# A change to a kernel

A Trainium2 kernel in Tile. Each change is traced through the code before it is run; then its result is given, and at the end why.

## The inputs

From the reference program:

~~~python
D_MODEL = 1024
BATCH = 1
SEQ = 1024
DEPTH = 1
DEC_BATCH = 8
DEC_SEQ = 16
PAST_LEN = 1024
CHUNK = 64
SSD_HEADS = 8
SSD_HEAD_DIM = 64
D_SSD = SSD_HEADS * SSD_HEAD_DIM
SSD_GROUPS = 2
D_STATE = 64
SSD_CONV = 4
D_XBC = D_SSD + 2 * SSD_GROUPS * D_STATE
D_SSD_IN = D_SSD + D_XBC + SSD_HEADS
ATTN_HEADS = 8
KV_HEADS = 2
HEAD_DIM = 64
D_ATTN = ATTN_HEADS * HEAD_DIM
D_KV = KV_HEADS * HEAD_DIM
WINDOW = 128
WIN_CHUNKS = WINDOW // CHUNK
D_MIX = D_SSD + D_ATTN
D_IN = D_SSD_IN + D_ATTN + 2 * D_KV
D_FF = 2816
FFN_CONV = 3
EPS = 1e-6
kernel_name = 'hybrid_ssd_swa_streaming_encoder'
~~~

The reference program's inputs, by name, type and shape:

~~~text
x_prompt: float32 [1, 1024, 1024]
x_sample: float32 [8, 16, 1024]
c_prompt: float32 [1, 1024]
c_sample: float32 [8, 1024]
state_ssm: float32 [1, 8, 8, 64, 64]
cache_conv_ssd: float32 [1, 8, 3, 768]
cache_attn_k: float32 [1, 8, 128, 2, 64]
cache_attn_v: float32 [1, 8, 128, 2, 64]
cache_conv_ffn: float32 [1, 8, 2, 5632]
w_ada: float32 [1, 1024, 6144]
b_ada: float32 [1, 6144]
norm_mix: float32 [1, 1024]
w_in: float32 [1, 1024, 2056]
conv_ssd_w: float32 [1, 4, 768]
conv_ssd_b: float32 [1, 768]
dt_bias: float32 [1, 8]
a_log: float32 [1, 8]
d_skip: float32 [1, 8]
ssd_norm: float32 [1, 512]
q_norm: float32 [1, 64]
k_norm: float32 [1, 64]
sinks: float32 [1, 8]
w_out: float32 [1, 1024, 1024]
norm_ffn: float32 [1, 1024]
w_up: float32 [1, 1024, 5632]
conv_ffn_w: float32 [1, 3, 5632]
conv_ffn_b: float32 [1, 5632]
w_down: float32 [1, 2816, 1024]
~~~

## The kernel

This version passes the check below. Parts that the changes do not touch are left out, as marked.

~~~python
from contextlib import ExitStack
import concourse.bass as bass
import concourse.tile as tile
from concourse import mybir
F32 = mybir.dt.float32
F32R = mybir.dt.float32r
BF16 = mybir.dt.bfloat16
AF = mybir.ActivationFunctionType
ALU = mybir.AluOpType
AX = mybir.AxisListType
PSUM = bass.MemoryType.PSUM
DRAM = bass.MemoryType.DRAM
P = 128
NT = 1152
GN = 384
EPS = 1e-6
NF = 22
HT = 576
HC = 288
NE = 6
LA = 3
KD = 11
CST = dict(ident=128, triu=128, btriu=128, strict=128, bstrict=128, sbias=144, bmask=8, ones=32,
           sel=1, expo=24, bada=48, nm=8, nf=8, cw=30, dtb=8, alog=8, dsk=4, ssdn=4, qn=1, kn=1,
           sink=8, sinks=1)
CO = {}
# ... lines 27 to 30 left out
NCST = _o
GB, CB = 3, 4
def body(ctx, tc, d):
    nc = tc.nc
    V, S, G_, T = nc.vector, nc.scalar, nc.gpsimd, nc.tensor
    pool = lambda name, **k: ctx.enter_context(tc.tile_pool(name=name, **k))
    main = pool("main", bufs=1)
    dram = pool("dram", bufs=1, space=DRAM)
    pst, rt = ExitStack(), ExitStack()
    pp = pst.enter_context(tc.tile_pool(name="pp", bufs=4, space=PSUM))
    rp_ = rt.enter_context(tc.tile_pool(name="acts", bufs=1, side="right"))
    x1d = dram.tile([P, 8, NT], F32, name="x1d")
    gd = dram.tile([NF, P, NT], F32, name="gd")
    p1d = dram.tile([NE, P, HT], F32, name="p1d")
    c11d = dram.tile([NE, P, HT], F32, name="c11d")
    lows = {nm: dram.tile([n, P, w], F32, name="low_" + nm)
            for nm, n, w in (("kv", 2, 1056), ("q", 4, 1024), ("f", 10, 1024), ("o", 8, 1024))}
    def R():
        return (rp_.tile([P, 4, GN], F32R, name="Rh", tag="Rh", bufs=6),
                rp_.tile([P, 4, GN], F32R, name="Rl", tag="Rl", bufs=6))
    def rawt():
        return main.tile([P, 1056], F32, name="raw", tag="raw", bufs=5)
    def gps(nm="g"):
        return pp.tile([P, 512], F32, name=nm, tag="g", bufs=GB)
    def cps(nm="c"):
        return pp.tile([P, 512], F32, name=nm, tag="c", bufs=CB)
    def mps(nm="m"):
        return pp.tile([P, 512], F32, name=nm, tag="m", bufs=8 - GB - CB)
    sys_wp = ['q']
    def unit(src, n, k):
        raw = rawt()
        nc.sync.dma_start(out=raw[:, :n], in_=src)
        wh = main.tile([P, 1056], F32R, name="wh", tag="wh", bufs=3)
        wl = main.tile([P, 1056], F32R, name="wl", tag="wl", bufs=3)
        S.copy(wh[:, :n], raw[:, :n])
        nm, g, u = k
        keep = 1 if nm in ("kv", "q") else 0
        if nm in lows and g > keep:
# ... lines 69 to 72 left out
        if nm in lows and g == keep:
# ... lines 74 to 92 left out
    def W(key, ahead=2):
        upto = min(len(units), pos[key] + 1 + ahead)
        while state["n"] < upto:
            k, src, n = units[state["n"]]
            made[k] = unit(src, n, k)
            state["n"] += 1
        return made.pop(key)
    cst = main.tile([P, NCST], F32, name="cst")
    C = {k: cst[:, o:o + n] for k, (o, n) in CO.items()}
    ident = C["ident"]
    mod = main.tile([P, 48, 9], F32, name="mod")
    cs = main.tile([P, 8, 32], F32, name="cs")
    nc.sync.dma_start(out=cs, in_=d["cT"])
    S.activation(cs, cs, AF.Silu)
    A1 = main.tile([P, 8, 9], F32, name="A1")
    A2 = main.tile([P, 8, 9], F32, name="A2")
    sm = lambda shape, tag, bufs=2: main.tile(shape, F32, name=tag, tag=tag, bufs=bufs)
    LATE = {"z", "qT", "xs", "rs", "ss", "sq"}
    fr, lt = ExitStack(), ExitStack()
    lp = lt.enter_context(tc.tile_pool(name="late", bufs=1, side="right"))
    fp = fr.enter_context(tc.tile_pool(name="front", bufs=1))
    ft = lambda shape, tag, bufs=1, dt=F32: (lp if tag in LATE else fp).tile(shape, dt, name=tag, tag=tag, bufs=bufs)
# ... lines 115 to 118 left out
    rstd2 = main.tile([P, 3, 3], F32, name="rstd2")
# ... lines 120 to 122 left out
    def ada_mm(ps, c, k0, n):
        for kt in range(k0, k0 + n):
            raw = rawt()
            nc.sync.dma_start(out=raw[:, :1024], in_=d["w_ada"][c - 2, kt])
            for i in range(4):
                g = 32 * i
                T.matmul(ps[g:g + 32, :256], cs[:, kt, :], raw[:, i * 256:(i + 1) * 256],
                         start=kt == k0, stop=kt == k0 + n - 1, tile_position=(0, g))
    def ada_end(c, ms, ps):
        p2 = ps[:, 256:]
        for i in range(2):
            T.transpose(p2[:, i * P:(i + 1) * P], ms[:, i * P:(i + 1) * P], ident)
        v = p2.rearrange("p (i g r) -> p g i r", i=2, g=4)[:, :, :, 0:9]
        f0 = 8 * c
        V.tensor_tensor(mod[:, f0:f0 + 8, :].rearrange("p (g i) r -> p g i r", i=2), v,
                        C["bada"][:, f0:f0 + 8].rearrange("p (g i) -> p g i", i=2).unsqueeze(3)
                        .broadcast_to([P, 4, 2, 9]), op=ALU.add)
# ... lines 140 to 161 left out
    def ada_part(i):
        c, k = divmod(i, 4)
        ps = gps("ada")
        ada_mm(ps, c, 2 * k, 2)
        if k == 0:
            acc_ms[c] = ft([P, 256], "ms", 1)
            V.tensor_copy(acc_ms[c], ps[:, :256])
        else:
            V.tensor_tensor(acc_ms[c], acc_ms[c], ps[:, :256], op=ALU.add)
        if k == 3:
            ada_end(c, acc_ms[c], ps)
    def scale_rows(A, norm, c0, half):
        s0 = c0 * 4 + 4 * half
        V.scalar_tensor_tensor(A[:, 4 * half:4 * half + 4, :], mod[:, s0:s0 + 4, :], 1.0,
                               norm[:, 4 * half:4 * half + 4].unsqueeze(2).broadcast_to([P, 4, 9]),
                               op0=ALU.add, op1=ALU.mult)
    def sq_sum(ss, src, first, tag="sq", eng=G_):
        if first:
            S.activation(ss, src, AF.Square)
        else:
            sq = ft([P, GN], tag, 2 if tag == "sq" else 3)
            S.activation(sq, src, AF.Square)
            eng.tensor_tensor(ss, ss, sq, op=ALU.add)
    def rstd_of(ss, n, out):
        p2 = mps("rstd")
        for t in range(3):
            T.matmul(p2[:, t:t + 1], ss[:, t * P:(t + 1) * P], C["ones"][:, 0:1], start=True, stop=True)
        V.tensor_scalar(out, p2[:, 0:3], 1.0 / n, EPS, op0=ALU.mult, op1=ALU.add)
        G_.tensor_tensor(out, out, C["expo"][:, :3], op=ALU.pow)
    def replicate(rstd, copy=False):
        rp = mps("replicate")
        for t in range(3):
            T.matmul(rp[:, t * P:(t + 1) * P], rstd[:, t:t + 1].broadcast_to([P, P]), ident,
                     start=True, stop=True)
        if not copy:
            return rp
        rs = ft([P, GN], "rs", 1)
        S.copy(rs, rp[:, :GN])
        return rs
    def modulate(g, src, rstd, A, c0):
        h = [R(), R()]
        for _ in mod_steps(g, src, rstd, A, c0, h):
            pass
        return h
    def mod_steps(g, src, rstd, A, c0, h):
        rp = replicate(rstd, True)
        n = GN if g < 2 else 256
        B = mod[:, 4 * c0:4 * c0 + 8, :]
        for kt in range(8):
# ... lines 211 to 233 left out
            V.scalar_tensor_tensor(hl[:, :n], xs[:, :n], B[:, kt, 0:1], hh[:, :n].bitcast(F32),
                                   op0=ALU.add, op1=ALU.subtract)
            if g == 2 and kt % 4 == 3 and isinstance(src, list):
                eng = (V, G_)[kt // 4]
# ... lines 238 to 245 left out
                S.copy(hv[0][:, :, 256:], xa)
                eng.tensor_tensor(hv[1][:, :, 256:], xa, hv[0][:, :, 256:].bitcast(F32), op=ALU.subtract)
    def s0_stats(g, src=None):
        if src is None:
# ... lines 250 to 263 left out
        return r
    def traced():
        return nc.cur_bb.bb.instructions[-1]
    def mm3(ps, lh, ll, rh, rl, first, last):
        T.matmul(ps, lh, rh, start=first, stop=False)
        T.matmul(ps, ll, rh, start=False, stop=False)
        T.matmul(ps, lh, rl, start=False, stop=last)
    def xk(h, kt):
        a, b = h[kt // 4]
        return a[:, kt % 4, :], b[:, kt % 4, :]
    def gemm_fm(ps, w, h, first=0):
        wh, wl = w
        for i in range(8):
            kt = (i + first) % 8
            xh, xl = xk(h, kt)
            c = slice(kt * P, (kt + 1) * P)
            mm3(ps, wh[:, c], wl[:, c], xh, xl, i == 0, i == 7)
    dts = {}
    def half(grp):
        return slice(64 * grp, 64 * grp + 64)
    def kv_mm(g, h, ps, us, ws=None, ks=range(4)):
        for u in us:
            wh, wl = ws or W(("kv", g, u))
            for t in range(3):
                for k in ks:
                    kt = 4 * u + k
                    xh, xl = xk(h, kt)
                    ts = slice(t * P, (t + 1) * P)
                    cc = slice(264 * k, 264 * k + 264)
                    mm3(ps[t][:, :264], xh[:, ts], xl[:, ts], wh[:, cc], wl[:, cc], kt == 0, kt == 7)
    def s1_kv(g, ps):
# ... lines 295 to 308 left out
        V.tensor_tensor(kv_, kv_, ss.unsqueeze(3).broadcast_to([P, 3, 2, 64]), op=ALU.mult)
        pt = mps("s1_kv")
        for t in range(3):
            T.transpose(pt[:, t * P:(t + 1) * P], kn[:, t, :], ident)
        if g > 0:
            for w in KH + KL:
                G_.tensor_copy(w[:, 0:P], w[:, GN:512].bitcast(F32))
        for i in range(2):
            r, o = half(i), half(1 - i)
            S.activation(KH[i][r, P:], pt[r, :GN], AF.Copy, scale=C["kn"][r])
            V.scalar_tensor_tensor(KL[i][r, P:], pt[r, :GN], C["kn"][r], KH[i][r, P:].bitcast(F32),
                                   op0=ALU.mult, op1=ALU.subtract)
            G_.tensor_copy(KH[i][o, P:], KH[i][r, P:].bitcast(F32))
            G_.tensor_copy(KL[i][o, P:], KL[i][r, P:].bitcast(F32))
# ... lines 323 to 328 left out
    def s1_dt(g, dt, dta):
# ... lines 330 to 332 left out
        D = lambda tag: sm([P, 3, 8], tag, 1)
# ... lines 334 to 336 left out
        V.tensor_tensor(ab, ab, dt, op=ALU.min)
        S.activation(e, ab, AF.Exp)
        V.tensor_scalar(ab, e, 2.0, None, op0=ALU.add)
        V.reciprocal(ab, ab)
        V.tensor_tensor(e, e, ab, op=ALU.mult)
        V.tensor_tensor(s2, e, e, op=ALU.mult)
# ... lines 343 to 345 left out
        V.scalar_tensor_tensor(po, po, 1.0, e, op0=ALU.add, op1=ALU.mult)
        V.tensor_scalar(dt, dt, 0.0, None, op0=ALU.max)
        V.scalar_tensor_tensor(dt, po, 2.0, dt, op0=ALU.mult, op1=ALU.add)
        V.tensor_tensor(dta, dt, aneg.unsqueeze(1).broadcast_to([P, 3, 8]), op=ALU.mult)
# ... lines 350 to 354 left out
        for a, b, m1, m2 in parts:
            T.matmul(pa[:, a:b], C[m1], dtf[:, a:b], start=True, stop=True)
            T.matmul(pa[:, 32 + a:32 + b], C[m2], dtf[:, a:b], start=True, stop=True)
        V.tensor_copy(acs.rearrange("p a b -> p (a b)"), pa[:, 0:24])
        S.activation(de.rearrange("p a b -> p (a b)"), pa[:, 32:56], AF.Exp)
        dts[g] = (dt, dta, acs, de)
    def q_mm(g, h, ps, us, ws=None):
        for u in us:
            wh, wl = ws or W(("q", g, u))
            for t in range(3):
                for k in range(2):
                    kt = 2 * u + k
                    xh, xl = xk(h, kt)
                    ts = slice(t * P, (t + 1) * P)
                    cc = slice(512 * k, 512 * k + 512)
                    mm3(ps[t], xh[:, ts], xl[:, ts], wh[:, cc], wl[:, cc], kt == 0, kt == 7)
    def s1_q(g, ps):
        QQ = [ft([P, 4, GN], tag, dt=F32R) for tag in ("qT", "qU")]
        for t in range(3):
# ... lines 374 to 384 left out
            for j in range(4):
                T.transpose(pt[:, j * P:(j + 1) * P], qn[:, j * P:(j + 1) * P], ident)
            if g == 2 and t == 2:
                qs = ft([P, 512], "qn", 3)
# ... lines 389 to 393 left out
            for i in range(2):
                r, o = half(i), half(1 - i)
                qh, ql = (QQ[i][a, :, t * P:(t + 1) * P] for a in (r, o))
                S.activation(qh, pv[r], AF.Copy, scale=C["qn"][r])
                V.scalar_tensor_tensor(ql, pv[r], C["qn"][r], qh.bitcast(F32), op0=ALU.mult, op1=ALU.subtract)
        return QQ
    def conv(g, f, ps, xbc):
        n = GN if g < 2 else 256
        raw = ft([P, 411], "craw", 2)
# ... lines 403 to 438 left out
    NORM = (G_, V)
    def softmax_tail(negm, tot, sink, n):
        es = sm([P, n], f"es{n}")
        V.tensor_tensor(es, sink, negm, op=ALU.add)
        S.activation(es, es, AF.Exp)
        V.tensor_tensor(tot, tot, es, op=ALU.add)
        V.reciprocal(tot, tot)
        return tot
    def attn_a(g, t, grp, qT):
# ... lines 448 to 457 left out
        for hp in range(2):
            s = cps("attn_s")[:, :2 * nk].rearrange("p (h k) -> p h k", h=2)
            h0 = 4 * grp + 2 * hp
            for i in range(2):
                T.matmul(s[:, i, :], slope[:, h0 + i, :], dist[:, b0:], start=True, stop=False)
                T.matmul(s[:, i, :], qT[grp][:, 2 * hp + i, sl], KH[grp][:, w0:w0 + nk], start=False, stop=False)
                T.matmul(s[:, i, :], qT[grp][:, 2 * hp + i, sl], KL[grp][:, w0:w0 + nk], start=False, stop=True)
            hs = slice(2 * hp, 2 * hp + 2)
            V.tensor_reduce(negm[:, hs], s, axis=AX.X, op=ALU.max)
# ... lines 467 to 474 left out
    def attn_b(a):
        Pv, nkt, _ = a
        PT = ft([P, 2, 512], "PT", 2)
        for kt in range(nkt):
            pt = cps("attn_t")
            for h in range(4):
                T.transpose(pt[:, h * P:(h + 1) * P], Pv[:, h, kt * P:(kt + 1) * P], ident)
            if kt == 0:
                S.copy(PT[:, kt, :], pt)
            else:
                V.tensor_copy(PT[:, kt, :], pt)
        return PT
    def attn_c(t, a, PTs, mix):
        _, nkt, kt0 = a
        sl = slice(t * P, (t + 1) * P)
        o = cps("attn_o")
        for kt in range(nkt):
            for grp in range(2):
                T.matmul(o[64 * grp:64 * grp + 64, :], vT[:, kt0 + kt, 64 * grp:64 * grp + 64], PTs[grp][:, kt, :],
                         start=kt == 0, stop=kt == nkt - 1, tile_position=(0, 64 * grp))
        ov = o.rearrange("p (h q) -> p h q", h=4)
        S.copy(mix[0][:, :, sl], ov)
        V.tensor_tensor(mix[1][:, :, sl], ov, mix[0][:, :, sl].bitcast(F32), op=ALU.subtract)
    def attention(g, qT, mix):
        n = 3 if g < 2 else 2
        a, b = {}, {}
        def A(i):
            if i < 2 * n:
                a[i] = attn_a(g, i // 2, i % 2, qT)
# ... lines 504 to 513 left out
    def attn_sample(qT, mix):
# ... lines 515 to 529 left out
        for b0 in (0, 3, 6):
            nb = min(3, 8 - b0)
            s = cps("attn_sample")[:, :432].rearrange("p (b k) -> p b k", b=3)
            for b in range(b0, b0 + nb):
                for grp in range(2):
                    rows = slice(64 * grp, 64 * grp + 64)
                    T.matmul(s[rows, b - b0, :], qs[rows, 64 * b:64 * b + 64], kcv[rows, b, :],
                             start=True, stop=True, tile_position=(64 * grp, 64 * grp))
            V.scalar_tensor_tensor(Pv[:, b0:b0 + nb, :], s[:, :nb, :], 0.125,
                                   C["sbias"].unsqueeze(1).broadcast_to([P, nb, 144]), op0=ALU.mult, op1=ALU.add)
        negm = sm([P, 8], "negm8", 1)
        sums = sm([P, 8], "sums8", 1)
        V.tensor_reduce(negm, Pv, axis=AX.X, op=ALU.max)
# ... lines 543 to 546 left out
        V.tensor_tensor(Pv, Pv, rinv.unsqueeze(2).broadcast_to([P, 8, 144]), op=ALU.mult)
        PT = ft([P, 2, 512], "PT", 2)
        PTv = PT.rearrange("p a (b r) -> p (a b) r", b=4)
        for half in range(2):
            pt = cps("attn_sample")
            for b in range(4):
                T.transpose(pt[:, b * P:(b + 1) * P], Pv[:, 4 * half + b, 0:128], ident)
            S.copy(PT[:, half, :], pt)
        po = cps("attn_sample")
        Po = ft([P, P], "ys")
        V.tensor_copy(Po.rearrange("p (b k) -> p b k", b=8), Pv[:, :, 128:144])
        T.transpose(po[:, 0:128], Po, ident)
        Pm = ft([P, 2, 512], "PT", 2)
        Pmv = Pm.rearrange("p a (b r) -> p (a b) r", b=4)
# ... lines 561 to 564 left out
        for grp in range(2):
            rows = slice(64 * grp, 64 * grp + 64)
            T.matmul(ov[rows], vT[:, 8, rows], Pmv[:, :, rows], start=True, stop=False, tile_position=(0, 64 * grp))
        for b in range(8):
            for grp in range(2):
                rows = slice(64 * grp, 64 * grp + 64)
                T.matmul(ov[rows, b, :], vc[b // 4][:, b % 4, rows], PTv[:, b, rows], start=False, stop=b == 7,
                         tile_position=(0, 64 * grp))
        o4 = o.rearrange("p (b r q) -> p r b q", b=8, r=4)
        mh = mix[0][:, :, 256:384].rearrange("p r (b q) -> p r b q", b=8)
        ml = mix[1][:, :, 256:384].rearrange("p r (b q) -> p r b q", b=8)
        for r in range(4):
            S.copy(mh[:, r], o4[:, r])
            V.tensor_tensor(ml[:, r], o4[:, r], mh[:, r].bitcast(F32), op=ALU.subtract)
    def ssd_1(g, t, xbc):
        gi = 3 * g + t
# ... lines 581 to 584 left out
        BT, CT = xbc[:, 0, sl], xbc[:, 1, sl]
# ... lines 586 to 588 left out
        gt = cps("ssd_gt")
        T.matmul(gt[:, 0:256], BT, cz.rearrange("p a b -> p (a b)"), start=True, stop=True)
        T.transpose(gt[:, 256:384], BT, ident)
        GT = ft([P, 2, P], "GT", 1)
        V.tensor_tensor(GT, gt[:, :256].rearrange("p (a b) -> p a b", a=2),
# ... lines 594 to 599 left out
        for grp in range(2):
            rp = cps("ssd_rp")
            for h in range(4):
                T.matmul(rp[:, h * P:(h + 1) * P], dta[:, 4 * grp + h:4 * grp + h + 1].broadcast_to([P, P]), msk,
                         start=True, stop=True)
            L, E = L2[:, grp], E2[:, grp]
            for h in range(4):
                V.tensor_scalar(L[:, h, :], rp[:, h * P:(h + 1) * P], acs[:, 4 * grp + h:4 * grp + h + 1], 0.0,
                                op0=ALU.subtract, op1=ALU.min)
            S.activation(E.rearrange("p a b -> p (a b)"), rp, AF.Exp)
            S.activation(L, L, AF.Exp)
# ... lines 611 to 615 left out
        for j in range(4):
            T.transpose(px[:, j * P:(j + 1) * P], xbc[:, 2 + j, sl], ident)
        xdt = ft([P, 8, 64], "xdt", 1)
        xw = ft([P, 8, 64], "xw", 2)
        V.tensor_tensor(xdt, px.rearrange("p (h d) -> p h d", h=8), dt.unsqueeze(2).broadcast_to([P, 8, 64]), op=ALU.mult)
        G_.tensor_tensor(xw, xdt, de.unsqueeze(2).broadcast_to([P, 8, 64]), op=ALU.mult)
        return Bt, ce, L2, E2, xdt, xw
    def ssd_2(g, t, xbc, z, one):
# ... lines 624 to 627 left out
        if samp:
            h0 = []
            for hf in range(2):
                hb = ft([P, 2, 512], "PT", 2) if hf == 0 else ft([P, 1152], "P", 2)[:, :1024].rearrange("p (a b) -> p a b", a=2)
                nc.sync.dma_start(out=hb.rearrange("p a b -> p (a b)"), in_=d["h0A"][hf])
                h0.append(hb.rearrange("p a (b k) -> p (a b) k", b=2))
        y = cps("ssd_y")
        for j in range(4):
            grp = j // 2
            j0 = j * P
            for c in range(2):
                h = 2 * j + c
                T.matmul(y[half(c), j0:j0 + P], xdt[:, h, :], L2[:, grp, h % 4, :],
                         start=True, stop=gi in (0, 8), tile_position=(0, 64 * c))
            if 0 < gi < 8:
                for c in range(2):
                    h = 2 * j + c
                    T.matmul(y[half(c), j0:j0 + P], sz[:, grp, 64 * (h % 4):64 * (h % 4) + 64], ce[:, h % 4, :],
                             start=False, stop=True, tile_position=(0, 64 * c))
        if samp:
            y2 = cps("ssd_y").rearrange("p (a g t) -> p g a t", a=2, g=2)
            cz = CZ[gi % 2]
            for b in range(8):
                bs = slice(16 * b, 16 * b + 16)
                for a in range(2):
                    T.matmul(y2[:, :, a, bs], h0[b // 4][:, b % 4, P * a:P * a + P], cz[:, :, bs], start=True, stop=True)
            for c in range(2):
                V.tensor_tensor(ce.rearrange("p (g a) t -> p g a t", g=2)[half(c)], y2[half(c)],
                                E2[half(c), :, c::2, :], op=ALU.mult)
        else:
            ps = cps("ssd_st")
            for grp in range(2):
                T.matmul(ps[half(grp), :256], Bt[:, half(grp)], xw[:, 4 * grp:4 * grp + 4, :],
                         start=True, stop=True, tile_position=(0, 64 * grp))
            for grp in range(2):
                sv = sz[half(grp), grp, :].rearrange("p (h d) -> p h d", h=4)
# ... lines 664 to 677 left out
    def ssd_state(one):
        Bt, ce, L2, E2, xdt, xw, hBs = one
        for j in range(4):
# ... lines 681 to 685 left out
            ps = cps("ssd_st")
            T.matmul(ps, xw[:, 2 * j:2 * j + 2, :], Bm.rearrange("p a b -> p (a b)"), start=True, stop=True)
            hB = hBs[:, 512 * (j % 3):512 * (j % 3) + 512].rearrange("p (b n) -> p b n", b=8)
            if j == 3:
# ... lines 690 to 695 left out
    def ssd_3(g, t, z, mix):
# ... lines 697 to 702 left out
        p2 = cps("ssd_n")
        T.matmul(p2[:, 0:1], ys, C["ones"][:, 0:1], start=True, stop=True)
        r = sm([P, 1], "rstdy")
        V.tensor_scalar(r, p2[:, 0:1], 1.0 / 512, EPS, op0=ALU.mult, op1=ALU.add)
        G_.tensor_tensor(r, r, C["expo"][:, :1], op=ALU.pow)
        rp = cps("ssd_n")
        T.matmul(rp[:, 0:P], r.broadcast_to([P, P]), ident, start=True, stop=True)
        for j in range(4):
            V.scalar_tensor_tensor(z[:, j, sl], z[:, j, sl], C["ssdn"][:, j:j + 1], rp[:, 0:P], op0=ALU.mult, op1=ALU.mult)
        S.copy(mix[0][:, :, sl], zv)
        V.tensor_tensor(mix[1][:, :, sl], zv, mix[0][:, :, sl].bitcast(F32), op=ALU.subtract)
    def ssd(g, xbc, z):
        mix = R()
# ... lines 716 to 727 left out
        if g == 2:
            with tc.issue_after(traced()):
                ssd_state(one[2] + (hBs,))
        return mix
    def out_proj(g, mix, keep=None, hook=None, ha=None):
        n = GN if g < 2 else 256
        ss = ft([P, GN], "ss", 1) if g < 2 else ha.tile([P, GN], F32, name="ss2")
        for o in range(8):
# ... lines 736 to 742 left out
            V.scalar_tensor_tensor(y[:, :n], ps[:, :n], g1[:, 0:1], xs[:, :n], op0=ALU.mult, op1=ALU.add)
            ev = traced()
            if g == 2:
                tm = sm([P, P], "tm", 1)
# ... lines 747 to 786 left out
    KH = [ft([P, 512], f"kh{i}", dt=F32R) for i in range(2)]
    KL = [ft([P, 512], f"kl{i}", dt=F32R) for i in range(2)]
# ... lines 789 to 791 left out
    CZ = [ft([P, 2, P], f"cz{i}") for i in range(2)]
# ... lines 793 to 812 left out
            qps = [gps("s1_q") for _ in range(3)]
            q_mm(g, hs[g], qps, [0, 1, 2, 3])
        qT = s1_q(g, qps)
        s1_dt(g, *dtp)
        mixA[g] = R()
        attention(g, qT, mixA[g])
        if g == 0:
            hs[1] = modulate(1, d["xT"][1], s0_stats(1), A1, 0)
        if g == 1:
            out_proj(0, [mixS[0], mixA[0]])
            hs[2] = modulate(2, d["xT"][2], s0_stats(2), A1, 0)
        dat[g] = s1_f(g, hs[g])
    for hf in range(2):
        scale_rows(A2, C["nf"], 8, hf)
    mixS[2] = ssd(2, *dat[2])
    kept = lambda tag: [rp_.tile([P, 4, GN], F32, name="x1k", tag=tag, bufs=6) for _ in range(2)]
    x1k = [kept("Rl"), kept("Rh")]
    for i in range(2):
        nc.sync.dma_start(out=x1k[0][i], in_=x1d[:, 4 * i:4 * i + 4, 0:GN])
    def scaled(g):
        rs = replicate(rstd2[:, g, :], True)
        for kt in range(8):
            xs = x1k[g][kt // 4][:, kt % 4, :]
            V.scalar_tensor_tensor(xs, xs, A2[:, kt, 0:1], rs, op0=ALU.mult, op1=ALU.mult)
            yield kt
    todo = scaled(0)
    out_proj(1, [mixS[1], mixA[1]], x1k[1], lambda ev: next(todo, None))
    for _ in todo:
        pass
    fr.close()
    lp_, hs_, fx = ExitStack(), ExitStack(), ExitStack()
    ha = lp_.enter_context(tc.tile_pool(name="ha", bufs=1, reuse_waits="tile"))
    operand = lambda pl, nm: tuple(pl.tile([P, 4, HT], F32R, name=nm + c, tag=nm + c) for c in "hl")
    B11, B21 = operand(ha, "B11"), operand(ha, "B21")
    def quarter(nm, dt=F32):
        return ha.tile([P, 4, HT], dt, name=nm, tag="X", bufs=4)
    X11, X21, X12, X22 = (quarter("X" + n) for n in ("11", "21", "12", "22"))
    M2 = mod[:, 24:32, :]
    evs = {}
    def split(op, x, ks):
        S.copy(op[0][:, ks, :], x[:, ks, :])
        evs["ACT"] = traced()
        V.tensor_tensor(op[1][:, ks, :], x[:, ks, :], op[0][:, ks, :].bitcast(F32), op=ALU.subtract)
    def tsums(c):
        V.tensor_tensor(X12[:, :, c], X22[:, :, c], X12[:, :, c], op=ALU.subtract)
        V.tensor_tensor(X11[:, :, c], X11[:, :, c], X12[:, :, c], op=ALU.add)
    def tsum4(c):
        V.tensor_tensor(X21[:, :, c], X21[:, :, c], X11[:, :, c], op=ALU.subtract)
    def both():
        s1 = scaled(1)
        for kt in range(8):
            for g in range(2):
                if g == 1:
                    next(s1)
                xs = x1k[g][kt // 4][:, kt % 4, :]
                x1, x2 = ((X11, X12), (X21, X22))[kt // 4]
                parts = [(x1[:, kt % 4, 0:GN], xs)] if g == 0 else [
                    (x1[:, kt % 4, GN:HT], xs[:, 0:192]), (x2[:, kt % 4, 0:192], xs[:, 192:GN])]
                for o, x in parts:
                    S.activation(o, x, AF.Identity, bias=M2[:, kt, 0:1])
                if g == 1:
                    split((B11, B21)[kt // 4], (X11, X21)[kt // 4], slice(kt % 4, kt % 4 + 1))
                yield
        tsums(slice(0, 192))
        tsum4(slice(0, 192))
    todo = both()
    def hook(ev):
        with tc.issue_after(ev):
            for _ in range(2):
                next(todo, None)
    ss2 = out_proj(2, [mixS[2], mixA[2]], [X12[:, :, 192:HT], X22[:, :, 192:HT]], hook, ha)
    for _ in todo:
        pass
    pst.close()
    pq = pool("pq", bufs=4, space=PSUM, reuse_waits="tile")
    def bank(nm):
        return pq.tile([P, 2, 512], F32, name=nm, tag="b", bufs=4)
    lt.close()
    rt.close()
    fp_ = fx.enter_context(tc.tile_pool(name="ffn", bufs=1, side="right", reuse_waits="tile"))
    hb = hs_.enter_context(tc.tile_pool(name="hb", bufs=1, side="right", reuse_waits="tile"))
    wt = lambda shape, tag, bufs=1, dt=F32: fp_.tile(shape, dt, name=tag, tag=tag, bufs=bufs)
    fw = wt([P, 44, 4], "fw")
    nc.sync.dma_start(out=fw, in_=d["fw"])
    fso = wt([P, 44, 18], "fso")
    nops = [0]
    cur = []
    def wop(x):
        i = nops[0] % 2
        nops[0] += 1
        if i == 0:
            cur[:] = [main.tile([P, 1056], F32R, name=nm, tag=nm, bufs=3) for nm in ("wh", "wl")]
        h, l = (t[:, 512 * i:512 * i + 512] for t in cur)
        S.copy(h, x)
        evs["ACT"] = traced()
        V.tensor_tensor(l, x, h.bitcast(F32), op=ALU.subtract)
        return h, l
    def product(ps, a, b, first=True):
        for c in range(2):
            cc = slice(HC * c, HC * c + HC)
            for kt in range(4):
                m = slice(kt * P, kt * P + P)
                for n, (x, y) in enumerate(((a[0], b[0]), (a[1], b[0]), (a[0], b[1]))):
                    T.matmul(ps[:, c, 0:HC], x[:, m], y[:, kt, cc], start=first and kt + n == 0,
                             stop=kt == 3 and n == 2, skip_group_check=True)
    def bk(ps):
        return ps[:, :, 0:HC]
    def two(x):
        return x.rearrange("p (c n) -> p c n", c=2)
    ntmp = [0]
    def tmp():
        ntmp[0] += 1
        return tm4[:, ntmp[0] % 4, :]
    def fill(j):
        u = rawt()
        nc.sync.dma_start(out=u[:, :1024], in_=d["w_up"][2 * j])
        X = bank("P1")
        product(X, wop(u[:, 0:512]), B11)
        pc = wt([P, NT], "uy", 2)
        p, c = pc[:, 0:HT], pc[:, HT:NT]
        S.copy(two(p), bk(X))
        nc.sync.dma_start(out=p1d[j], in_=p)
        Y = bank("P2")
        product(Y, wop(u[:, 512:1024]), B21)
        V.tensor_tensor(two(c), two(p), bk(Y), op=ALU.add)
        nc.sync.dma_start(out=c11d[j], in_=c)
    def mod2(q):
        Xq = (X12, X22)[q]
        for kt in range(4 * q, 4 * q + 4):
            xs = Xq[:, kt % 4, 192:448]
            V.scalar_tensor_tensor(xs, xs, A2[:, kt, 0:1], rs[:, :256], op0=ALU.mult, op1=ALU.mult)
            S.activation(xs, xs, AF.Identity, bias=M2[:, kt, 0:1])
        kk = slice(4 * q, 4 * q + 4)
        xa = Xq[:, :, 448:HT]
        xv = xa.rearrange("p k (b q) -> p k b q", b=8)
        bc = lambda m: m[:, kk, 1:9].unsqueeze(3).broadcast_to([P, 4, 8, 16])
        V.tensor_tensor(xa, xa, rs[:, 256:GN].unsqueeze(1).broadcast_to([P, 4, P]), op=ALU.mult)
        V.tensor_tensor(xv, xv, bc(A2), op=ALU.mult)
        V.tensor_tensor(xv, xv, bc(M2), op=ALU.add)
    hi = {nm: hb.tile([P, 4, HT], F32R, name=nm, tag=nm) for nm in ("B22", "B22l", "T4", "T3", "T1", "T2", "T2l")}
    def halves(nm, x, l):
        h = hi[nm]
        for k0 in (0, 2):
            split((h, l), x, slice(k0, k0 + 2))
        return h, l
    fill(0)
    rb = bank("rst")
    for t in range(3):
        T.matmul(rb[:, 0, t:t + 1], ss2[:, t * P:(t + 1) * P], C["ones"][:, 0:1], start=True, stop=True)
    r2 = rstd2[:, 2, :]
    V.tensor_scalar(r2, rb[:, 0, 0:3], 1.0 / 1024, EPS, op0=ALU.mult, op1=ALU.add)
    G_.tensor_tensor(r2, r2, C["expo"][:, :3], op=ALU.pow)
    fill(1)
    for t in range(3):
        T.matmul(rb[:, 1, t * P:(t + 1) * P], r2[:, t:t + 1].broadcast_to([P, P]), ident, start=True, stop=True)
    rs = rb[:, 1, 0:GN]
    fill(2)
    mod2(0)
    mod2(1)
    fill(3)
    tsums(slice(192, HT))
    fill(4)
    T2 = halves("T2", X11, hi["T2l"])
    ev2 = traced()
    with tc.issue_after(ev2), tc.issue_after(evs["ACT"]):
        tsum4(slice(192, HT))
        B22 = halves("B22", X22, hi["B22l"])
        V.tensor_tensor(X22, X22, X11, op=ALU.subtract)
    fill(5)
    T1 = halves("T1", X22, quarter("T1l", F32R))
    ev1 = traced()
    T3 = halves("T3", X12, quarter("T3l", F32R))
    T4 = halves("T4", X21, quarter("T4l", F32R))
    tm4 = quarter("tm4")
    def opened(u):
        raw = wt([P, 1170], "uraw", 3)
        V.memset(raw[:, 0:2], 0.0)
        rv = raw[:, 1026:1170].rearrange("p (b q) -> p b q", b=8)
        ca = wt([P, 8, 2], "cfc", 2)
        nc.sync.dma_start(out=ca, in_=d["cfc"][:, u])
        V.tensor_copy(rv[:, :, 0:2], ca)
        return raw, rv
    def half1(dst):
        return dst[0][:, 2:2 + HT]
    def half2(dst, e, ps):
        raw, rv = dst
        V.tensor_tensor(raw[:, 578:866], e[:, 0:288], ps[:, 0, 0:288], op=ALU.add)
        V.tensor_tensor(raw[:, 866:1026], e[:, 288:448], ps[:, 1, 0:160], op=ALU.add)
        V.tensor_tensor(rv[:, :, 2:18], e[:, 448:576].rearrange("p (b q) -> p b q", b=8),
                        ps[:, 1, 160:288].rearrange("p (b q) -> p b q", b=8), op=ALU.add)
    def conv_ff(u, dst, late=False):
        raw, rv = dst
        if u // 2 == NF - 1 and not late:
            late_convs.append((u, dst))
            return
        y = wt([P, NT], "uy", 2)
        k = fw[:, u, :]
        yv = y[:, 1024:].rearrange("p (b q) -> p b q", b=8)
        S.activation(y[:, :1024], raw[:, 2:1026], AF.Identity, bias=k[:, 3:4], scale=k[:, 2:3])
        S.activation(yv, rv[:, :, 2:18], AF.Identity, bias=k[:, 3:4], scale=k[:, 2:3])
        for j in range(2):
            V.scalar_tensor_tensor(y[:, :1024], raw[:, j:j + 1024], k[:, j:j + 1], y[:, :1024], op0=ALU.mult, op1=ALU.add)
            V.scalar_tensor_tensor(yv, rv[:, :, j:j + 16], k[:, j:j + 1], yv, op0=ALU.mult, op1=ALU.add)
        G_.tensor_copy(fso[:, u, 0:2], raw[:, 1024:1026])
        G_.tensor_copy(fso[:, u, 2:18].rearrange("p (b q) -> p b q", b=8), rv[:, :, 16:18])
        if u % 2:
            S.activation(y, y, AF.Silu)
            gates[u // 2] = y
            return
        j = u // 2
        V.tensor_tensor(y, y, gates.pop(j), op=ALU.mult)
        if order.index(j) < KD:
            V.tensor_tensor(y[:, HT:], y[:, HT:], y[:, :HT], op=ALU.subtract)
        nc.sync.dma_start(out=gd[j], in_=y)
    late_convs, gates = [], {}
    class Pair:
        def __init__(q, j):
            q.j, q.early = j, j < NE
        def load(q):
            q.u, q.g = rawt(), rawt()
            nc.sync.dma_start(out=q.u[:, :1024], in_=d["w_up"][2 * q.j])
            nc.sync.dma_start(out=q.g[:, :1024], in_=d["w_up"][2 * q.j + 1])
            q.A11, q.A12, q.A21, q.A22 = q.u[:, 0:512], q.u[:, 512:1024], q.g[:, 0:512], q.g[:, 512:1024]
        def sums(q):
            q.S1 = wt([P, 512], "S1", 2)
            V.tensor_tensor(q.S1, q.A21, q.A22, op=ALU.add)
            V.tensor_tensor(q.A21, q.A11, q.A21, op=ALU.subtract)
            V.tensor_tensor(q.A11, q.S1, q.A11, op=ALU.subtract)
        def evac(q, dst, ps):
            if q.early:
                V.tensor_tensor(two(dst), two(q.p), bk(ps), op=ALU.add)
            else:
                S.copy(two(dst), bk(ps))
        def prep(q, n):
            if n == "P1":
                q.o = {"P1": wop(q.A11)}
                q.sums()
                return
            if n == "P6" and q.early:
                q.o = {}
                q.sums()
            if n == "P3":
                V.tensor_tensor(q.A12, q.A12, q.A11, op=ALU.subtract)
            q.o[n] = wop({"P6": q.A11, "P5": q.S1, "P7": q.A21, "P2": q.A12, "P4": q.A22, "P3": q.A12}[n])
        def run(q, n):
            a = q.o.pop(n)
            if n == "P1":
                q.X = bank("P1")
                product(q.X, a, B11)
                q.p = tmp()
                q.evac(q.p, q.X)
            elif n == "P6":
                if q.early:
                    q.X = bank("P6")
                    q.p = tmp()
                    nc.sync.dma_start(out=q.p, in_=p1d[q.j])
                product(q.X, a, T2, q.early)
                q.U2 = wt([P, NT], "uy", 2)[:, :HT] if q.j == NF - 1 else tmp()
                q.evac(q.U2, q.X)
            elif n == "P5":
                q.Z = bank("P5")
                product(q.Z, a, T1)
                if q.early:
                    q.c22()
            elif n == "P7":
                product(q.X, a, T3, False)
                q.U3 = tmp()
                q.evac(q.U3, q.X)
                if q.early:
                    q.ru = opened(2 * q.j)
                    nc.sync.dma_start(out=half1(q.ru), in_=c11d[q.j])
                else:
                    q.c22()
            elif n == "P2":
                Y = bank("P2")
                product(Y, a, B21)
                q.ru = opened(2 * q.j)
                V.tensor_tensor(two(half1(q.ru)), two(q.p), bk(Y), op=ALU.add)
            elif n == "P4":
                product(q.X, a, T4, False)
                q.evac(half1(q.rg), q.X)
                conv_ff(2 * q.j + 1, q.rg)
            else:
                product(q.Z, a, B22, False)
                if q.j < NF - 1:
                    half2(q.ru, q.U2, q.Z)
                conv_ff(2 * q.j, q.ru)
        def c22(q):
            q.rg = opened(2 * q.j + 1)
            half2(q.rg, q.U3, q.Z)
    order = []
    late_ = list(range(NE, NF))
    for j in range(NE):
        order += [late_.pop(0), j]
    order += late_
    seq, prev = [], None
    for j in order:
        q = Pair(j)
        p3 = [(prev, "P3")] if prev else []
        if q.early:
            seq += [(q, "P6")] + p3 + [(q, n) for n in ("P7", "P5", "P4")]
        else:
            seq += [(q, "P1")] + p3 + [(q, n) for n in ("P6", "P5", "P7", "P2", "P4")]
        prev = q
    seq.append((prev, "P3"))
    firsts = [i for i, (q, n) in enumerate(seq) if n == ("P6" if q.early else "P1")]
    loaded, prepped = 0, 0
    for i in range(len(seq)):
        while loaded < len(firsts) and firsts[max(loaded - 1, 0)] <= i + 1:
            seq[firsts[loaded]][0].load()
            loaded += 1
        while prepped < min(len(seq), i + 1 + LA):
            with tc.issue_after(ev2 if prepped < 3 else ev1):
                seq[prepped][0].prep(seq[prepped][1])
            prepped += 1
        seq[i][0].run(seq[i][1])
    hs_.close()
    lp_.close()
    ds = ExitStack()
    dl = pool("downl", bufs=1, reuse_waits="tile")
    WA = [dl.tile([P, 1024], F32, name=f"wa_{m}") for m in range(KD)]
    WB = [[None, dl.tile([P, 512], F32, name=f"wbh_{m}")] for m in range(KD)]
    for m in range(KD - 4):
        WB[m][0] = dl.tile([P, 512], F32, name=f"wbl_{m}")
    xrs = [dl.tile([P, 4, HT], F32, name=f"xr_{i}") for i in range(3)]
    pbuf = dl.tile([P, 4, HT], F32, name="pbuf")
    T2s = [dl.tile([P, HT], F32, name="T2_0")]
    lo_, hi_ = slice(0, 512), slice(512, 1024)
    t1, t2 = slice(0, HT), slice(HT, NT)
    K1, K2 = order[:KD], order[KD:]
    SEQ = [(n, m) for n in ("P1", "P6", "P7", "P4", "P2", "P5", "P3") for m in range(KD)]
    SRC = dict(P1=[(K1, t1)], P6=[(K1, t2), (K2, t2)], P7=[(K1, t1)], P4=[(K2, t1)], P2=[(K2, t1)],
               P5=[(K1, t2)], P3=[(K2, t2)])
    raws, ops = {}, {}
    st = dict(loaded=0, prepped=0)
    def wload(k, t, c):
        nc.sync.dma_start(out=t, in_=d["w_down"][k, :, c])
    def dload(s):
        n, m = SEQ[s]
        if n == "P1":
            wload(K1[m], WA[m][:, lo_], lo_)
        raws[s] = []
        for kk, c in SRC[n]:
            r = rawt()
            nc.sync.dma_start(out=r[:, :HT], in_=gd[kk[m], :, c])
            raws[s].append(r)
        evs["SP"] = traced()
        if n == "P1":
            wload(K1[m], WA[m][:, hi_], hi_)
        with tc.issue_after(evs["SP"]):
            if n == "P1" and m > 3:
                wload(K2[m - 4], WB[m - 4][1], hi_)
            elif n == "P6" and m < 4:
                wload(K2[m + 7], WB[m + 7][1], hi_)
            elif n == "P7":
                wload(K2[m], WB[m][0], lo_)
    def bop(x):
        h = dl.tile([P, HT], F32R, name="gh", tag="gh", bufs=4)
        l = dl.tile([P, HT], F32R, name="gl", tag="gl", bufs=4)
        S.copy(h, x)
        V.tensor_tensor(l, x, h.bitcast(F32), op=ALU.subtract)
        return h, l
    def dprep(s):
        n, m = SEQ[s]
        rs_ = raws.pop(s)
        x = rs_[0][:, :HT]
        tt = V.tensor_tensor
        a11, a21 = WA[m][:, lo_], WA[m][:, hi_]
        a12, a22 = WB[m]
        if n == "P1":
            a, b = wop(a11), bop(x)
            tt(a11, a11, a21, op=ALU.subtract)
        elif n == "P6":
            y = rs_[1]
            tt(T2s[m], y[:, :HT], x, op=ALU.subtract)
            tt(y[:, :512], a22, a11, op=ALU.subtract)
            a, b = wop(y[:, :512]), bop(T2s[m])
        elif n == "P7":
            tt(x, T2s[m], x, op=ALU.subtract)
            a, b = wop(a11), bop(x)
            with tc.issue_after(traced()):
                tt(a21, a21, a22, op=ALU.add)
        elif n == "P4":
            tt(x, x, T2s[m], op=ALU.subtract)
            a, b = wop(a22), bop(x)
        elif n == "P2":
            a, b = wop(a12), bop(x)
            with tc.issue_after(traced()):
                tt(a12, a12, a22, op=ALU.subtract)
        elif n == "P5":
            a, b = wop(a21), bop(x)
            with tc.issue_after(traced()):
                tt(a12, a12, a11, op=ALU.add)
        else:
            a, b = wop(a12), bop(x)
        ops[s] = a, b
        return traced()
    def held():
        return sum(len(r) for r in raws.values())
    def advance(upto):
        ev = None
        while st["prepped"] < min(len(SEQ), upto):
            while st["loaded"] < min(len(SEQ), st["prepped"] + 4):
                n, m = SEQ[st["loaded"]]
                if held() + len(SRC[n]) > 5:
                    break
                dload(st["loaded"])
                st["loaded"] += 1
            ev = evs["DVE"] = dprep(st["prepped"])
            st["prepped"] += 1
        return ev
    def resid(t, r, c):
        nc.sync.dma_start(out=t, in_=x1d[:, 4 * r:4 * r + 4, c])
        return t
    def fma(x, o, r, c, ps=None, p=None):
# ... lines 1228 to 1237 left out
        else:
            parts = [(x[:, 0:448], p[:, 0:448])]
            sp = p[:, 448:HT]
        for y, q in parts:
            V.scalar_tensor_tensor(y, q, g2[:, 0:1], y, op0=ALU.mult, op1=ALU.add)
        tm = sm([P, P], "tm", 1)
        V.tensor_tensor(tm.rearrange("p (b q) -> p b q", b=8), sp.rearrange("p (b q) -> p b q", b=8),
                        g2[:, 1:9].unsqueeze(2).broadcast_to([P, 8, 16]), op=ALU.mult)
        V.tensor_tensor(x[:, 448:HT], x[:, 448:HT], tm, op=ALU.add)
    def done(x, o, r, c):
        nc.sync.dma_start(out=d["yT"][4 * r + o, :, c], in_=x)
    def dmul(acc, s, o):
        n, m = SEQ[s]
        a, b = ops[s]
        first = m == 0 and n in ("P1", "P2", "P5")
        oc = slice(o * P, (o + 1) * P)
        for c in range(2):
            cc = slice(HC * c, HC * c + HC)
            for i, (x, y) in enumerate(((a[0], b[0]), (a[1], b[0]), (a[0], b[1]))):
                T.matmul(acc[o][:, c, 0:HC], x[:, oc], y[:, cc], start=first and i == 0,
                         stop=m == KD - 1 and i == 2, skip_group_check=True)
    HOME = dict(P1=(0, t1), P6=(0, t2), P7=(1, t2))
    FIN = dict(P4=(1, t1), P2=(0, t1), P5=(1, t2), P3=(0, t2))
    xr, hold = {}, []
    ev = advance(1)
    with tc.issue_after(ev):
        half2(prev.ru, prev.U2, prev.Z)
    for c in late_convs:
        with tc.issue_after(evs["ACT"]):
            ev = advance(st["prepped"] + 1)
        with tc.issue_after(ev), tc.issue_after(evs["ACT"]):
            conv_ff(*c, True)
    nc.sync.dma_start(out=d["o_cf"], in_=fso)
    fx.close()
    dr = ds.enter_context(tc.tile_pool(name="downr", bufs=1, side="right", reuse_waits="tile"))
    T2s += [dr.tile([P, HT], F32, name=f"T2_{m}") for m in range(1, KD)]
    for m in range(KD - 4, KD):
        WB[m][0] = dr.tile([P, 512], F32, name=f"wbl_{m}")
    nt = len(SEQ)
    TAIL = 4
    for s in range(nt):
# ... lines 1279 to 1282 left out
        for h in {("P6", 1): [HOME["P1"]], ("P7", 1): [HOME["P6"]], ("P7", 8): [HOME["P7"]]}.get((n, m), []):
            with tc.issue_after(evs["SP"]):
                xr[h] = resid(xrs.pop(0), *h)
        m0 = 3 if n == "P4" else KD - 4
        if m0 <= m < m0 + 4 and hold:
            h, p = hold[0]
            with tc.issue_after(evs["DVE"]):
                fma(xr[h][:, m - m0, :], m - m0, *h, p=p[:, m - m0, :])
            if m == m0 + 3:
                hold.clear()
        if (n, m) == ("P4", 7):
            with tc.issue_after(evs["SP"]):
                xr[FIN[n]] = resid(pbuf, *FIN[n])
        if s < nt - TAIL:
            for o in range(4):
                dmul(acc, s, o)
        elif s == nt - 1:
            for o in range(4):
                for q in range(nt - TAIL, nt):
# ... lines 1302 to 1315 left out
def kernel(**inputs):
# ... lines 1317 to 1320 left out
    I = {k: np.asarray(v) for k, v in inputs.items()}
    f = np.float32
    cc = lambda a: np.ascontiguousarray(a)
    def fm(v):
        return v.reshape(-1, P).T
    x = np.concatenate([I["x_prompt"][0], I["x_sample"].reshape(P, 1024)], 0)
    A = {}
# ... lines 1328 to 1346 left out
    A["w_out"] = cc(wo.reshape(8, P, 8, P).transpose(2, 1, 0, 3).reshape(8, P, 1024))
    wu = I["w_up"][0].reshape(8, P, 2, NF, P).transpose(3, 2, 1, 0, 4)
    A["w_up"] = cc(wu.reshape(44, P, 1024))
    A["w_down"] = cc(I["w_down"][0].reshape(NF, P, 1024))
    s, t = np.arange(P)[:, None], np.arange(P)[None, :]
    blk = (s // 16) == (t // 16)
# ... lines 1353 to 1356 left out
    parts = dict(
        ident=np.eye(P), triu=s <= t, btriu=(s <= t) & blk, strict=s > t, bstrict=(s > t) & blk,
        sbias=-slope[r_ // 16][:, None] * np.abs((r_ % 16)[:, None] + 128 - k_[None, :]),
        bmask=(r_ // 16)[:, None] == np.arange(8)[None, :], ones=np.ones((P, 32)),
        sel=(r_ % 32 == 0)[:, None], expo=np.full((P, 24), -0.5),
        bada=fm(I["b_ada"][0]), nm=fm(I["norm_mix"][0]), nf=fm(I["norm_ffn"][0]),
        dtb=rep(I["dt_bias"][0]), alog=rep(I["a_log"][0]),
        dsk=fm(np.repeat(I["d_skip"][0], 64)), ssdn=fm(I["ssd_norm"][0]),
        qn=np.tile(I["q_norm"][0], 2)[:, None], kn=np.tile(I["k_norm"][0], 2)[:, None],
# ... lines 1366 to 1383 left out
    fw = np.concatenate([I["conv_ffn_w"][0], I["conv_ffn_b"]], 0)
    A["fw"] = cc(fw.reshape(4, 2, NF, P).transpose(3, 2, 1, 0).reshape(P, 44, 4))
    A["cfc"] = cc(I["cache_conv_ffn"][0].reshape(8, 2, 2, NF, P).transpose(4, 3, 2, 0, 1).reshape(P, 44, 8, 2))
    O = dict(yT=(8, P, NT), o_cs=(P, 6, 27), o_ks=(P, 8, P), o_vs=(112, 8, P), o_vo=(P, P), o_hp=(P, 256),
             o_hs=(4, P, 8, 64), o_kp=(P, P), o_vp=(P, P), o_cf=(P, 44, 18))
    nc = _bacc.Bacc("TRN2", target_bir_lowering=False, num_devices=1, dynamic_dma_scratch_size=1024)
    d = {}
    for k, a in A.items():
        d[k] = nc.dram_tensor("in_" + k, a.shape, mybir.dt.from_np(a.dtype), kind="ExternalInput").ap()
    for k, sh in O.items():
        d[k] = nc.dram_tensor("out_" + k, sh, F32, kind="ExternalOutput").ap()
    with tile.TileContext(nc, schedule_with_timeline_sim=True) as tc:
        with ExitStack() as ctx:
            body(ctx, tc, d)
    r = _run(nc, [{"in_" + k: a for k, a in A.items()}], core_ids=[0]).results[0]
    g = {k: np.asarray(r["out_" + k]) for k in O}
    y = g["yT"].transpose(2, 0, 1).reshape(NT, 1024)
    hp = g["o_hp"].reshape(2, 64, 4, 64).transpose(0, 2, 3, 1).reshape(1, 1, 8, 64, 64)
    hs = g["o_hs"].reshape(4, 2, 64, 8, 64).transpose(3, 0, 1, 2, 4).reshape(1, 8, 8, 64, 64)
# ... lines 1403 to 1408 left out
    vs = np.concatenate([g["o_vs"].transpose(1, 0, 2), g["o_vo"].reshape(8, 16, P)], 1).reshape(1, 8, P, 2, 64)
    cf = g["o_cf"].reshape(P, NF, 2, 18).transpose(3, 2, 1, 0).reshape(18, 2 * NF * P)
    return (cc(y[:1024])[None], cc(y[1024:]).reshape(8, 16, 1024), cc(hp), cc(hs), cc(cs[:3])[None, None],
            cc(cs[3:]).reshape(1, 8, 3, 768), cc(kp), cc(ks), cc(vp), cc(vs), cc(cf[:2])[None, None],
            cc(cf[2:]).reshape(1, 8, 2, 2 * NF * P))
~~~

## The check

Each version is built for the chip and then run in the instruction-level simulator with its race detector on. The run must end, and the outputs must be finite and agree with the reference within bounds. A version can fail by a data race, a semaphore race, a deadlock, NaN or inf, wrong values, a read of memory that it has not written, or a refusal by the build. The simulator fills memory that was never written with NaN and refuses most reads of bytes that still belong to an earlier tile. Tile gives a tile its slot at its first write; tiles of one tag take their slots in the order in which the code first writes them, while other ready work may be reordered; a deadlock over slots is found when the kernel is built.

## Change 1, to the kernel above

~~~diff
--- before.py
+++ after.py
@@ -846,7 +846,7 @@
     B11, B21 = operand(ha, "B11"), operand(ha, "B21")
     def quarter(nm, dt=F32):
         return ha.tile([P, 4, HT], dt, name=nm, tag="X", bufs=4)
-    X11, X21, X12, X22 = (quarter("X" + n) for n in ("11", "21", "12", "22"))
+    X11, X12, X21, X22 = (quarter("X" + n) for n in ("11", "12", "21", "22"))
     M2 = mod[:, 24:32, :]
     evs = {}
     def split(op, x, ks):
@@ -923,7 +923,7 @@
     def tmp():
         ntmp[0] += 1
         return tm4[:, ntmp[0] % 4, :]
-    def fill(j):
+    def fill(j, mid=None):
         u = rawt()
         nc.sync.dma_start(out=u[:, :1024], in_=d["w_up"][2 * j])
         X = bank("P1")
@@ -932,6 +932,8 @@
         p, c = pc[:, 0:HT], pc[:, HT:NT]
         S.copy(two(p), bk(X))
         nc.sync.dma_start(out=p1d[j], in_=p)
+        if mid:
+            mid()
         Y = bank("P2")
         product(Y, wop(u[:, 512:1024]), B21)
         V.tensor_tensor(two(c), two(p), bk(Y), op=ALU.add)
@@ -949,7 +951,7 @@
         V.tensor_tensor(xa, xa, rs[:, 256:GN].unsqueeze(1).broadcast_to([P, 4, P]), op=ALU.mult)
         V.tensor_tensor(xv, xv, bc(A2), op=ALU.mult)
         V.tensor_tensor(xv, xv, bc(M2), op=ALU.add)
-    hi = {nm: hb.tile([P, 4, HT], F32R, name=nm, tag=nm) for nm in ("B22", "B22l", "T4", "T3", "T1", "T2", "T2l")}
+    hi = {nm: hb.tile([P, 4, HT], F32R, name=nm, tag=nm) for nm in ("B22", "T1l", "T4", "T3", "T1", "T2", "T2l")}
     def halves(nm, x, l):
         h = hi[nm]
         for k0 in (0, 2):
@@ -962,9 +964,10 @@
     r2 = rstd2[:, 2, :]
     V.tensor_scalar(r2, rb[:, 0, 0:3], 1.0 / 1024, EPS, op0=ALU.mult, op1=ALU.add)
     G_.tensor_tensor(r2, r2, C["expo"][:, :3], op=ALU.pow)
-    fill(1)
-    for t in range(3):
-        T.matmul(rb[:, 1, t * P:(t + 1) * P], r2[:, t:t + 1].broadcast_to([P, P]), ident, start=True, stop=True)
+    def rows():
+        for t in range(3):
+            T.matmul(rb[:, 1, t * P:(t + 1) * P], r2[:, t:t + 1].broadcast_to([P, P]), ident, start=True, stop=True)
+    fill(1, rows)
     rs = rb[:, 1, 0:GN]
     fill(2)
     mod2(0)
@@ -975,14 +978,17 @@
     T2 = halves("T2", X11, hi["T2l"])
     ev2 = traced()
     with tc.issue_after(ev2), tc.issue_after(evs["ACT"]):
+        V.tensor_tensor(X11, X22, X11, op=ALU.subtract)
+        T1 = halves("T1", X11, hi["T1l"])
+    fill(5)
+    T3 = halves("T3", X12, quarter("T3l", F32R))
+    ev1 = traced()
+    with tc.issue_after(ev1), tc.issue_after(evs["ACT"]):
         tsum4(slice(192, HT))
-        B22 = halves("B22", X22, hi["B22l"])
-        V.tensor_tensor(X22, X22, X11, op=ALU.subtract)
-    fill(5)
-    T1 = halves("T1", X22, quarter("T1l", F32R))
-    ev1 = traced()
-    T3 = halves("T3", X12, quarter("T3l", F32R))
-    T4 = halves("T4", X21, quarter("T4l", F32R))
+        T4 = halves("T4", X21, quarter("T4l", F32R))
+    ev4 = traced()
+    with tc.issue_after(ev4), tc.issue_after(evs["ACT"]):
+        B22 = halves("B22", X22, quarter("B22l", F32R))
     tm4 = quarter("tm4")
     def opened(u):
         raw = wt([P, 1170], "uraw", 3)
@@ -1059,7 +1065,11 @@
             if n == "P1":
                 q.X = bank("P1")
                 product(q.X, a, B11)
-                q.p = tmp()
+                if q.j == order[0]:
+                    a = wt([P, NT], "uy", 2)
+                    q.p, q.U2 = a[:, :HT], a[:, HT:]
+                else:
+                    q.p = tmp()
                 q.evac(q.p, q.X)
             elif n == "P6":
                 if q.early:
@@ -1067,7 +1077,10 @@
                     q.p = tmp()
                     nc.sync.dma_start(out=q.p, in_=p1d[q.j])
                 product(q.X, a, T2, q.early)
-                q.U2 = wt([P, NT], "uy", 2)[:, :HT] if q.j == NF - 1 else tmp()
+                if q.j == NF - 1:
+                    q.U2 = wt([P, NT], "uy", 2)[:, :HT]
+                elif q.j != order[0]:
+                    q.U2 = tmp()
                 q.evac(q.U2, q.X)
             elif n == "P5":
                 q.Z = bank("P5")
@@ -1122,7 +1135,7 @@
             seq[firsts[loaded]][0].load()
             loaded += 1
         while prepped < min(len(seq), i + 1 + LA):
-            with tc.issue_after(ev2 if prepped < 3 else ev1):
+            with tc.issue_after(ev2 if prepped < 4 else ev1 if prepped < 6 else ev4):
                 seq[prepped][0].prep(seq[prepped][1])
             prepped += 1
         seq[i][0].run(seq[i][1])
~~~

### Trace

1. The diff, hunk by hunk.
 - `quarter` tuple: creation order of the four tag-"X" tiles becomes X11, X12, X21, X22 (`bufs=4`).
 - `fill(j, mid=None)`: an optional call between the P1 drain and the P2 product.
 - `hi`: the name "B22l" becomes "T1l"; there are still seven tiles in `hb`.
 - `rows`: the three matmuls into `rb[:, 1, ...]` move inside `fill(1)`.
 - T-block: X11 now receives `X22 - X11` in place, T1 is split from X11 into `hi["T1l"]`, then `fill(5)`. T3 follows with T3l from tag "X", then `tsum4` and T4 under `issue_after(ev1)`, then B22 under `issue_after(ev4)`, then tm4.
 - `run` P1 and P6: for `order[0]`, `p` and `U2` lie in one "uy" tile instead of `tm4`.
 - Main loop: `issue_after` picks ev2 below 4, ev1 below 6, ev4 after.

2. Tuple order. Names and unpacking agree: `X11, X12, X21, X22` with "11","12","21","22". The keyed uses, such as `((X11, X12), (X21, X22))`, go by name. No value changes. Which tile each later tag-"X" tile must replace is taken up in step 6.

3. `fill` and `rows`. Do the matmuls read something not yet written? `r2` is written by `V.tensor_scalar(r2, rb[:, 0, 0:3], ...)` and then by the `pow`, both before `fill(1, rows)` in the code, so Tile tracks the dependence. The rows land in `rb[:, 1, ...]`, the second 512-column half of the `rb` tile, a bank other than `rb[:, 0]`; the three outputs lie in columns 0 to 383, and each starts its own columns. Tag "b" has four tiles: fill(0) takes two, rb a third, fill(1)'s P1 the fourth, and its P2 reuses a finished fill(0) tile. `rs` is read first in `mod2`, after. Closed.

4. `uy` for the first pair. `order[0]` is `late_.pop(0)` = 6, which is not early, so it runs P1, P6, P5, P7, P2, P4, P3. In P1, `a` is rebound only after `product(q.X, a, B11)` has used it. The tile has NT = 1152 columns; `a[:, :HT]` and `a[:, HT:]` are 576 each. U2 is written at P6 and read in `half2(q.ru, q.U2, q.Z)` at P3, so this "uy" tile lives until there. P4 of pair 6 calls `conv_ff(13, ...)`, which takes a second "uy" tile and keeps it as `gates[6]`. Next in `seq` come P6 of pair 0 and then P3 of pair 6: `half2` finishes with U2, and `conv_ff(12)` takes a third "uy" tile, reusing the slot of the first one, whose last read is that `half2`. Two slots suffice. Closed.

5. The values in the T-block. After `tsums`, X12 = X22 - X12 and X11 = X11 + X12, and T2 is split from X11. In the earlier code `tsum4` then does X21 = X21 - X11 with X11 still holding T2's value, and X22 = X22 - X11 becomes T1. Now `V.tensor_tensor(X11, X22, X11, op=ALU.subtract)` comes first, so X11 holds T1's value. Does anything read X11 under its old meaning afterwards? `tsum4` is unchanged: `V.tensor_tensor(X21[:, :, c], X21[:, :, c], X11[:, :, c], op=ALU.subtract)`. It is called for columns 192 to 575 after the overwrite. Columns 0 to 191 were already done in `both()` with the old X11. So T4 would be X21 - T2 in the first 192 columns and X21 - T1 in the remaining 384. Taken alone, that is a wrong value; whether the kernel gets so far depends on slots.

6. Slots of tag "X", four of them. X11, X12, X21 and X22 hold all four after `out_proj(2)` and `both`. The fifth tile in the tag is T3l, since T1l now lies in `hb`. T3l's first write is the `V.tensor_tensor(op[1][:, ks, :], ...)` in the first `split` of `halves("T3", X12, ...)`, with ks = 0:2. Which tile can be released by then? A release depends on all accessors of the tile.
 - X11: split for T1 earlier, but read again by `tsum4(slice(192, HT))` later in the code.
 - X12: read by the T3 split itself, including its second half ks = 2:4, so not free before T3l is written.
 - X21: accessed by `tsum4`, then by the T4 split.
 - X22: read by the B22 split, last of all.
 So T3l needs at least one of X11's `tsum4` read, the T4 split or the B22 split to finish first.

7. Can the scheduler move one of those in front of T3l's first write? Without further edges `tsum4` could be issued early, as it depends only on X11 and X21. But `ev1 = traced()` is taken right after the T3 halves, so ev1 is the VectorE subtract of the second half, which writes T3l. `with tc.issue_after(ev1), tc.issue_after(evs["ACT"])` encloses `tsum4`, and each VectorE instruction in it gets an edge to ev1. So `tsum4` follows T3l's write. T4's VectorE subtracts have the same edge. Its ScalarE copies read X21 after `tsum4` and also follow `evs["ACT"]`. B22's VectorE subtracts follow ev4, which is the end of T4. X12's last read is ev1 itself.
 The cycle is: T3l's first write waits for a slot; X11's slot waits for `tsum4`; `tsum4` waits for ev1; ev1 is a later write of T3l. The other three slots are released later still or by ev1.

8. Was the earlier code free of this? There the fifth tile was T1l, and X11's last read, `V.tensor_tensor(X22, X22, X11, ...)`, came before it under ev2 only, so X11's slot came free first. In the new order the plan is T3l on X11, T4l on X12, B22l on X21, tm4 on X22, which works only if X11 has no reader after T1's split. `tsum4` is that reader.

9. Remaining place: the loop's ev2, ev1 and ev4. The early operands are wop sums that write tags "wh" and "wl", and `ev4` is defined before the loop. This adds no way out of step 7.

10. Weighing. Two faults share one cause, the X11 overwrite placed ahead of `tsum4`. The wrong T4 needs the kernel to run. The slot cycle is independent of timing and is met while the kernel is scheduled at build. The forecast is a deadlock over the slots of tag "X"; wrong values would follow only if the slots did not block.

Verdict before the run: it deadlocks (chance of passing: 3 in 100).

### Result

The version deadlocked.

~~~text
DeadlockException: Deadlock detected!
Tile uraw_6394 (needed by I-6395, InstMemset from kernel.py::995) is waiting for a slot of tag 'uraw' (without tag= or offset=, a tile's tag is its name) of pool 'ffn' (bufs=3); all of that tag's slots are held by uraw_6170, uraw_6206, uraw_6358.
Tile cfc_6641 (needed by I-6642, InstDMACopy from kernel.py::998) is waiting for a slot of tag 'cfc' (without tag= or offset=, a tile's tag is its name) of pool 'ffn' (bufs=2); all of that tag's slots are held by cfc_6396, cfc_6605.
Tile T3l_6013 (needed by I-6015, InstTensorTensor from kernel.py::855) is waiting for a slot of tag 'X' of pool 'ha' (bufs=4); all of that tag's slots are held by X11_5195, X12_5196, X21_5197, X22_5198.
Tile raw_6213 (needed by I-6215, InstDMACopy from kernel.py::1040) is waiting for a slot of tag 'raw' (without tag= or offset=, a tile's tag is its name) of pool 'main' (bufs=5); all of that tag's slots are held by raw_6030, raw_6031, raw_6034, raw_6035, raw_6212.
If the tiles on a line above must be live at the same time, raise bufs= for their tag or give some of them another tag.
  line 1408, in kernel: with tile.TileContext(nc, schedule_with_timeline_sim=True) as tc:
~~~

## Trying a fix

Step 7 found this fault: T3l_6013 (I-6015, line 855) waits for tag X, bufs=4, held by X11_5195, X12_5196, X21_5197 and X22_5198. tsum4 must precede the overwrite of X11, which also cures step 5's wrong T4.

~~~diff
--- before.py
+++ after.py
@@ -979,4 +979,5 @@
     ev2 = traced()
     with tc.issue_after(ev2), tc.issue_after(evs["ACT"]):
+        tsum4(slice(192, HT))
         V.tensor_tensor(X11, X22, X11, op=ALU.subtract)
         T1 = halves("T1", X11, hi["T1l"])
@@ -985,5 +986,4 @@
     ev1 = traced()
     with tc.issue_after(ev1), tc.issue_after(evs["ACT"]):
-        tsum4(slice(192, HT))
         T4 = halves("T4", X21, quarter("T4l", F32R))
     ev4 = traced()
~~~

tsum4 reads T2's value in X11 and then has no edge to ev1. T1's split becomes X11's last reader, so T3l, T4l, B22l and tm4 can take the slots of X11, X12, X21 and X22 in turn. No tile is added and T4 is whole again. The remaining risk is a second cycle through tm4, the uy tiles or ev4 that the first hid; the counts in the trace speak against one. Chance of passing: 88 in 100.

The patched version passed the check.

The run confirms that with `tsum4` ahead of the overwrite the build completes and the values are within bounds; the patched version was not run on a chip. The patch cures the fault for the check. It gives up one part of the change, the placing of `tsum4` after T3: its VectorE work now stands before T1's split. The other hunks passed only together, so none is proven alone.

## Why change 1 failed

Two rules of Tile decide the case: a tile gets its slot at its first write, and a slot is released only after all accessors of its tile. In the earlier kernel `tsum4` and X11's last read, `V.tensor_tensor(X22, X22, X11, op=ALU.subtract)`, stood under `ev2`, ahead of the fifth tile, T1l, so X11 could be freed.

On a chip. The build stops while the instructions are being ordered, so no program exists and nothing reaches a chip.

The trace in hindsight. The forecast was right, and step 7 decided it, on the holders and the first writer that step 6 names. Step 10 is wrong that both faults come from the X11 overwrite placed ahead of `tsum4`: that order makes the wrong T4, while the slot cycle comes from `tsum4` standing under `ev1`, as step 7 says. Step 8 is too strict in saying that X11 may have no reader after T1's split: for the slot, a reader there does no harm if it is not ordered behind a write to T3l. Step 9 is thin: it mentions only "wh" and "wl", while `sums` also writes "S1", but nothing rests on that. Step 5's wrong T4 was never run, because the build stopped first. The patched version does not have it, since `tsum4` there precedes the overwrite. The deciding steps rested on no left-out lines.

To carry over. When a change puts another tile first into a full tag, list every remaining access, read or write, to the tile meant to yield its slot. Check that none is ordered, by `issue_after` or by any other dependence, behind a write to the new tile, and that an in-place overwrite does not precede a reader of the old value.
